# A change to a kernel

A Trainium2 kernel in raw Bass. Each change is traced through the code before it is run; then its result is given, and at the end why.

## The inputs

From the reference program:

~~~python
D_MODEL = 1024
BATCH = 1
SEQ = 256
DEPTH = 1
SC_WIDTH = D_MODEL // 4
SC_GROUPS = 4
SC_KERNEL = 3
SB_HEAD_DIM = 64
SB_HEADS = (D_MODEL // 4) // SB_HEAD_DIM
SB_WIDTH = SB_HEADS * SB_HEAD_DIM
SB_BLOCK = 128
SSM_INNER = D_MODEL // 2
SSM_HEAD_DIM = 64
SSM_HEADS = SSM_INNER // SSM_HEAD_DIM
SSM_GROUPS = 2
SSM_STATE = 64
SSM_CONV = 4
SSM_CHUNK = 256
SSM_CONV_DIM = SSM_INNER + 2 * SSM_GROUPS * SSM_STATE
N_BRANCH = 3
FFN_HIDDEN = -(-8 * D_MODEL // (3 * 256)) * 256
NORM_EPS = 1e-6
N_MOD = 6
PROJ_SIZES = (SC_WIDTH, SC_WIDTH, SC_WIDTH,
              SB_WIDTH, SB_WIDTH, SB_WIDTH,
              SSM_INNER, SSM_CONV_DIM, SSM_HEADS,
              D_MODEL, D_MODEL, D_MODEL)
IN_PROJ = sum(PROJ_SIZES)
MIX_WIDTH = D_MODEL
ATTN_WIDTH = MIX_WIDTH // 2
POOL_WIDTH = MIX_WIDTH - ATTN_WIDTH
N_HEADS = 8
HEAD_DIM = ATTN_WIDTH // N_HEADS
DILATED_BRANCHES = ((128, 1), (512, 4), (2048, 16))
MAX_SPAN = 2048
Q_BLOCK = 128
POOL_WINDOWS = (2, 4, 8, 16)
def setup_inputs(seed=0):
    out = dict(first_inputs(seed))
    for name, value in second_inputs(seed + 1).items():
        if name != "x":
            out[name + "_2"] = value
    return out
def setup_inputs(seed=0):
    import zlib
    import numpy as np
    out = dict(_drawn_inputs(seed))
    spreads = {}
    factors = {'ssm_conv_b': 8.0,
     'ssm_d': 6.394,
     'ssm_norm_w': 4.662,
     'b_ada_2': 5.412,
     'norm1_g_2': 5.341,
     'pool_scale_2': 3.599,
     'norm2_g_2': 3.697}
    for name, (base, spread) in spreads.items():
        noise = np.random.default_rng([zlib.crc32(name.encode()), seed]).standard_normal(out[name].shape)
        drawn = base * np.exp(spread * noise) if base else spread * noise
        out[name] = __import__('jax').numpy.asarray(drawn.astype(out[name].dtype))
    for name, factor in factors.items():
        out[name] = (out[name] * factor).astype(out[name].dtype)
    return out
~~~

## The kernel

This version passes the check below. Parts that the changes do not touch are left out, as marked.

~~~python
from contextlib import ExitStack
import numpy as np
import concourse.bass as bass
from concourse import mybir
ALU = mybir.AluOpType
ACT = mybir.ActivationFunctionType
F32 = mybir.dt.float32
F32R = mybir.dt.float32r
U32 = mybir.dt.uint32
X = mybir.AxisListType.X
P = 128
D = 1024
T = 256
NT = T // P
KC = D // P
UNIT = 2048
RING = 3
# ... lines 18 to 20 left out
TOPK = 16
# ... lines 22 to 30 left out
ORDER = [("xbc", j) for j in range(3)] + [("sc", j) for j in range(3)] + [("qk", 0), ("qk", 1), ("v", 0)]
# ... lines 32 to 39 left out
AT = {name: n for n, name in enumerate(ORDER)}
UNITS = len(ORDER)
# ... lines 42 to 51 stand in the diff
    if n < LATE_AT:
        return n - EARLY_ROWS
# ... lines 54 to 62 left out
    last = EXPERTS_EACH - FEW
# ... lines 64 to 76 left out
SMALL_N = _at
def build(nc, stream, mod_w, small, x, band, final_g, experts, out):
# ... lines 79 to 85 stand in the diff
        def rounded(name, host, at, *dims):
            t = nc.alloc_sbuf_tensor_at(name, [P, int(np.prod(dims))], F32R, offset=start[host] + 4 * at)
            return cut(t, 0, *dims)
        def cut(t, at, *dims):
            n = int(np.prod(dims))
            v = t[:, at:at + n]
            if len(dims) == 2:
                return v.rearrange("p (a b) -> p a b", a=dims[0])
            if len(dims) == 3:
                return v.rearrange("p (a b c) -> p a b c", a=dims[0], b=dims[1])
            return v
        ring = sb("ring", RING * UNIT)
        mod_ring = sb("mod_ring", 2 * UNIT)
        gate_area = sb("gate_area", 24 * T)
# ... lines 100 to 104 left out
        xn = sb("xn", NT * D)[:, :].rearrange("p (t d) -> p t d", t=NT)
        hT_flat = sb("hT", KC * T)
        hT = hT_flat[:, :].rearrange("p (k t) -> p k t", k=KC)
        mT_flat = sb("mT", KC * T)
        mT = mT_flat[:, :].rearrange("p (k t) -> p k t", k=KC)
        diag = sb("diag", D)
        gate_row = sb("gate_row", D)
        spare = sb("spare", UNIT)
# ... lines 113 to 115 left out
        cols = sb("cols", 64)
        stat = sb("stat", 64)
        dtb = sb("dtb", 192)
        ps = ctx.enter_context(nc.psum_tensor("ps", [P, 8, 512], F32))
        BM, BX = 2, 7
        B3 = 3
# ... lines 122 to 124 left out
        slot = [cut(ring, s * UNIT, UNIT) for s in range(RING)]
        gates = cut(gate_area, 0, 24, T)
# ... lines 127 to 147 left out
        sc = cut(areaA, 3090, 6, T)
        cx = cut(areaA, 4626, 2, T + 2)
        ya = cut(areaA, 5142, 2, T)
        qk = cut(areaA, 5654, 4, T)
        v1 = cut(areaA, 6678, NT, T)
        zg = cut(areaA, 7190, 4, T)
        sbl = cut(areaB, 0, 4, 384)
        sba = cut(areaB, 1536, 4, 384)
# ... lines 156 to 163 left out
        hid = cut(areaA, 512, 2, T)
        hid_h, hid_l = rounded("hid_h", "areaA", 1024, 2, T), rounded("hid_l", "areaA", 512, 2, T)
# ... lines 166 to 171 stand in the diff
        band_sb = cut(areaA, 4096, NT, 4, T)
        pooled = cut(areaA, 6144, 4, T)
# ... lines 174 to 200 left out
        w_in = [sem(f"w_in{s}") for s in range(RING)]
        unit_done = sem("unit_done")
# ... lines 203 to 207 left out
        evac = sem("evac")
        diag_ready, row_mm, row_ready = sem("diag_ready"), sem("row_mm"), sem("row_ready")
        dt_mm, dt_lin, dt_exp, dt_one, dt_log, a_exp, a_ready = (
            sem("dt_mm"), sem("dt_lin"), sem("dt_exp"), sem("dt_one"), sem("dt_log"), sem("a_exp"), sem("a_ready"))
        conv_done, xbc_ready = sem("conv_done"), sem("xbc_ready")
        sb_z, sb_log, sb_lk, sb_sum, sb_arg, sb_att, sb_out, sb_y = (
            sem("sb_z"), sem("sb_log"), sem("sb_lk"), sem("sb_sum"), sem("sb_arg"), sem("sb_att"), sem("sb_out"),
# ... lines 215 to 221 left out
        res_done = sem("res_done")
        silu_done, hid_ready, hid_step = sem("silu_done"), sem("hid_ready"), sem("hid_step")
# ... lines 224 to 229 stand in the diff
        at_read = sem("at_read")
        pool_mm, pool_ev, pool_out, pool_y = sem("pool_mm"), sem("pool_ev"), sem("pool_out"), sem("pool_y")
# ... lines 232 to 241 left out
        mod_early_in = [sem(f"mod_early_in{n}") for n in range(MOD_EARLY)]
        mod_summed, mod_used, mod_read = sem("mod_summed"), sem("mod_used"), sem("mod_read")
# ... lines 244 to 246 left out
        class Steps:
# ... lines 248 to 252 left out
            def wait(self, back=0):
                self.eng.wait_ge(self.s, self.n - back)
        block = ctx.enter_context(nc.Block())
        @block.sync
        def _(sp):
            n_c, n_late = SMALL["c2"][1], SMALL["pool_w"][0]
            sp.dma_start(sm[:, 0:n_c], small[:, 0:n_c]).then_inc(c_in, 16)
            def load_pair(j):
                for m in (2 * j, 2 * j + 1):
                    sp.dma_start(mod_place(m), mod_w[m]).then_inc(mod_arrived(m)[0], 16)
            def first_load(s):
                sp.dma_start(slot[s], stream[s]).then_inc(w_in[s], 16)
            load_pair(0)
            sp.dma_start(x_sb, x).then_inc(x_in, 16)
            sp.dma_start(sm[:, n_c:n_late], small[:, n_c:n_late]).then_inc(small_in, 16)
            load_pair(1)
            load_pair(2)
            first_load(0)
# ... lines 271 to 277 stand in the diff
                    sp.wait_ge(lo_pool, RING * i + (s - RING + 1 - SPLIT0))
                else:
                    sp.wait_ge(unit_done, RING * i + (s - RING + 1))
# ... lines 281 to 287 stand in the diff
                load(edge, s, RING * edge + s >= SPLIT0 + RING)
            with sp.Fori(edge + 1, edge2) as i:
                for s in range(RING):
# ... lines 291 to 295 left out
            sp.wait_ge(out_ready, 1)
            sp.dma_start(out[0:P, :], xn[:, 0, :]).then_inc(out_done, 16)
            for b in range(2):
                sp.wait_ge(out_ready, 2 + b)
                sp.dma_start(out[P:2 * P, 512 * b:512 * b + 512], xn[:, 1, 512 * b:512 * b + 512]).then_inc(out_done, 16)
            sp.wait_ge(out_done, 48)
        @block.tensor
        def _(pe):
# ... lines 304 to 310 stand in the diff
                    if m < MOD_EARLY and not columns:
                        at = 8 * (m % 2) + 2 * (m // 2) + b
                        o = ps[:, early_bank(m // 2), at:at + 1]
                    else:
                        o = columns[b] if columns else ps[:, BM, 2 * m + b:2 * m + b + 1]
                    at = T * sum_place(m) + b * P
# ... lines 317 to 319 left out
            def mod_units(*ms):
                for m in ms:
                    pe.wait_ge(mod_summed, m + 1)
                    if m in MOD_READS:
                        pe.wait_ge(mod_read, MOD_EARLY // 2 + MOD_READS.index(m))
                    elif m in (4, 6):
                        pe.wait_ge(mod_read, (1, 3)[m // 2 - 2])
                    mod_sum_over_partitions(m)
            def gemm_T(w, bank, rhs, new=None):
                for b in range(2):
                    for k in range(KC):
                        if new is not None and b == 0:
                            hT_chunk(new, k)
                        at = (b * KC + k) * P
                        last = mm(ps[:, bank, b * T:(b + 1) * T], w[:, at:at + P], rhs[:, k, :],
                                  start=(k == 0), stop=(k == KC - 1))
                return last
# ... lines 337 to 341 left out
            def mm3(o, lhs, rhs, start, stop, **kw):
                mm(o, lhs[1], rhs[0], start=start, stop=False, **kw)
                mm(o, lhs[0], rhs[1], start=False, stop=False, **kw)
                return mm(o, lhs[0], rhs[0], start=False, stop=stop, **kw)
            hT_parts = (hT_h, hT_l)
            def gemm3_T(w, bank, new=None):
                for b in range(2):
                    for k in range(KC):
                        if new is not None and b == 0:
                            hT_chunk(new, k)
                        at = (b * KC + k) * P
# ... lines 353 to 356 left out
            def bank_free():
                n = evacs[0]
                evacs[0] += 1
# ... lines 360 to 368 stand in the diff
                    for k in range(KC):
                        last = nc.tensor.transpose(ps[:, B3 + k // 2, (k % 2) * T + t * P:(k % 2) * T + (t + 1) * P],
                                                   xn[:, t, k * P:(k + 1) * P], c_("ident"))
# ... lines 372 to 392 left out
            def wide(kind, j, lhs, late_first=False):
                w = arrived(kind, j)
                bank = B3 + 2 * (j // 2)
                for t in range(NT):
                    for k in range(4):
                        kk = 4 * (j % 2) + k
                        last = mm(ps[:, bank + t, :], lhs[:, kk, t * P:(t + 1) * P], w[:, 512 * k:512 * k + 512],
                                  start=(kk == (4 if late_first else 0)), stop=(kk == (3 if late_first else KC - 1)),
                                  skip_group_check=late_first)
                last.then_inc(unit_done, 1)
# ... lines 403 to 406 left out
            def xbc_part(j, *ks):
                w = arrived("xbc", j)
                for b in range(2):
                    for k in ks:
                        pe.wait_ge(hT_act, k + 1)
                        at = (b * KC + k) * P
                        last = mm(ps[:, (0, 1, BX)[j], b * T:(b + 1) * T], w[:, at:at + P], hT[:, k, :],
                                  start=(k == 0 and b == 0), stop=(k == KC - 1), skip_group_check=True)
                if KC - 1 in ks:
                    last.then_inc(unit_done, 1)
# ... lines 417 to 423 left out
            mod_units(6, 7)
            xbc_part(2, 2, 3, 4, 5)
# ... lines 426 to 448 stand in the diff
                q, k = qk[r, h // 2, :], qk[r, 2 + h // 2, :]
                if part == 0:
# ... lines 451 to 456 stand in the diff
            last.then_inc(sb_z, 1)
            for j in range(2):
                proj_T("z", j)
            for j in range(12):
                proj_T("gl", j)
                if j == 3:
                    mod_units(*range(8, 12))
                if j == 2:
                    pe.wait_ge(sb_lk, 1)
                    for h in range(4):
                        sb_scores(h, 0, False)
                        mm(ps[:, B3 + h, P:T], c_("ones"), sbl[:, h, T:T + P], start=False, stop=False)
                        mm(ps[:, B3 + h, 0:T], c_("suffix"), sbl[:, h, 0:T], start=False, stop=True)
# ... lines 470 to 481 left out
                if j == 5:
                    pe.wait_ge(a_ready, 1)
                    pe.wait_ge(x_tok_ready, NT)
                    acs = ps[:, BX, 0:16]
# ... lines 486 to 491 stand in the diff
                    pe.wait_ge(evac, 9)
                    for h in range(4):
                        r = slice(64 * (h % 2), 64 * (h % 2) + 64)
                        o = ps[r, BX, (h // 2) * T:(h // 2) * T + T]
                        mm(o, v1[:, 0, 64 * h:64 * h + 64], sba[:, h, 0:T], start=True, stop=True)
                        last = mm(o[:, P:T], v1[:, 1, 64 * h:64 * h + 64], sba[:, h, T:T + P], start=False, stop=True,
                                  skip_group_check=True)
# ... lines 499 to 501 left out
                    for h in range(8):
                        o = ps[:, B3 + h // 2, (h % 2) * T:(h % 2) * T + T]
                        mm(o, a_rep[:, h, :], sm[:, lo:lo + T], start=True, stop=True)
# ... lines 505 to 511 stand in the diff
                        r = slice(64 * g, 64 * g + 64)
                        mm(ps[:, B3 + g, 0:T], xbc[r, 4, 0:P], xbc[r, 5, :], start=True, stop=True)
                        last = mm(ps[:, B3 + g, T:T + P], xbc[r, 4, P:T], xbc[r, 5, P:T], start=True, stop=True)
                    last.then_inc(bc_mm, 1)
                if j == 8:
                    pe.wait_ge(w_ready, 16)
                    for h in range(8):
# ... lines 519 to 522 left out
                        last = mm(o[:, P:T], x_tok[:, 1, 64 * h:64 * h + 64], decay[:, h, T:T + P], start=False, stop=True,
                                  skip_group_check=True)
# ... lines 525 to 536 left out
            for j in range(4):
                if j == 1:
                    pe.wait_ge(yms, 1)
                    pe.wait_ge(evac, 23)
# ... lines 541 to 544 left out
                at = 0
# ... lines 546 to 561 left out
            def down(w, first, final):
                for f in range(2):
                    for t in range(NT):
                        for n in range(2):
                            cols_f = slice(f * D + 512 * n, f * D + 512 * n + 512)
                            last = mm3(ps[:, B3 + 2 * n + t, :],
                                       [v[:, f, t * P:(t + 1) * P] for v in (hid_h, hid_l)],
                                       [v[:, cols_f] for v in w], first and f == 0, final and f == 1,
                                       skip_group_check=True)
# ... lines 571 to 771 left out
        def _(act):
# ... lines 773 to 786 left out
            def hT_part(n):
                for k in range(KC) if n == 0 else (0, 1, 4, 5):
                    act.wait_ge(x_T, KC // 2 * n + k // 2 + 1)
                    src = ps[:, B3 + k // 2, (k % 2) * T:(k % 2) * T + T]
# ... lines 791 to 796 stand in the diff
                act.wait_ge(col_ready, 15)
                for k in range(KC):
# ... lines 799 to 810 stand in the diff
            def half_copy(n, h, half):
                act.wait_ge(row_mm, 2 * n + h + 1)
                A(half, ps[:, BX, :], ACT.Identity).then_inc(row_ready, 1)
# ... lines 814 to 818 left out
            A(cols[:, 48:64], c_("c", 0, 16), ACT.Silu).then_inc(c_silu, 1)
            act.wait_ge(x_in, 16)
            squares(0, [x_sb[:, t, :] for t in range(NT)], [xn[:, t, :] for t in range(NT)])
            square_root(0, 2)
# ... lines 823 to 844 stand in the diff
            step.wait()
# ... lines 846 to 866 stand in the diff
                if j == 6:
# ... lines 868 to 878 left out
            act.wait_ge(unit_done, DONE("wo", 3))
# ... lines 880 to 886 left out
            for f in range(2):
                act.wait_ge(unit_done, DONE("gu", f))
                A(sg[:, f, :], ps[:, f, 0:T], ACT.Silu).then_inc(silu_done, 1)
                split_hi(SPLIT0 + 3 + f)
            with act.Fori(1, PAIRS) as i:
                for f in range(2):
                    act.wait_ge(unit_done, 3 * i + (AT["gu", 2 + f] - 3 + 1))
                    act.wait_ge(hid_ready, 2 * i + (f - 1))
                    A(sg[:, f, :], ps[:, f, 0:T], ACT.Silu).then_inc(silu_done, 1)
# ... lines 896 to 900 left out
            act.wait_ge(unit_done, DONE("dn", PAIRS - 1))
# ... lines 902 to 918 left out
            def att_exp(b):
                act.wait_ge(at_max, b + 1)
                for n in range(4):
                    for t, (lo, hi) in enumerate(((0, P), (P, 384))):
                        A(pnrm[:, n, lo:hi], pexp[:, n, lo:hi], ACT.Exp, scale=0.125,
                          bias=stat[:, 4 * t + n:4 * t + n + 1]).then_inc(at_exp, 1)
# ... lines 925 to 943 left out
            for g in range(4):
                A(mT[:, 4 + g, :], flat_ps[:, g * T:(g + 1) * T], ACT.Identity,
                  scale=c_("pool_scale", g, g + 1)).then_inc(act_step if g < 3 else pool_y, 1)
# ... lines 947 to 982 left out
            def gate_exp(n):
                act.wait_ge(top_v, n + 1)
                v = gate_h[0][:, n, :] if n < 2 else gate_h[(n - 1) % 2]
                A(v, v, ACT.Exp).then_inc(top_exp, 1)
# ... lines 987 to 996 left out
            for g in range(HEADS * GROUPS):
# ... lines 998 to 1004 left out
                if g == HEADS * GROUPS - 2:
                    act.wait_ge(res_done, NT * 3 + 1)
                    A(xn[:, 0, :], x_sb[:, 0, :], ACT.Square, accum_out=stat[:, 16:17]).then_inc(sq_sum, 1)
# ... lines 1008 to 1016 left out
        def _(pool):
            def load_mods(m0, m1):
                with pool.Fori(m0 // 2, m1 // 2) as i:
                    for n in range(2):
                        pool.wait_ge(mod_summed, 2 * i + (n - 1))
                        pool.sem_inc(pool_go, 1)
# ... lines 1023 to 1029 stand in the diff
                pool.dma_start(cut(mod_ring, (m % 2) * UNIT, UNIT),
                               mod_w[bass.ds(i * 2 + m, 1)].rearrange("o p n -> p (o n)")).then_inc(mod_in[m % 2], 16)
            def split_lo(u, i=0):
                s = u % RING
                pool.wait_ge(hi_ready, i * RING + (u - SPLIT0 + 1))
                nc.gpsimd.tensor_tensor(w_lo[s][:, HALF:], slot[s][:, HALF:], w_hi[s][:, HALF:].bitcast(F32),
                                        ALU.subtract).then_inc(lo_pool, 1)
            def hT_split(n):
                for m, k in enumerate((0, 1, 4, 5)):
# ... lines 1039 to 1044 stand in the diff
            split_lo(SPLIT0 + 2)
            split_lo(SPLIT0 + 3)
# ... lines 1047 to 1060 left out
            for n in range(EXPERTS_EACH):
# ... lines 1062 to 1066 left out
                if n == LATE_AT:
                    pool.wait_ge(unit_done, DONE("wq", HEADS - 1))
# ... lines 1069 to 1074 left out
        def _(dve):
# ... lines 1076 to 1096 left out
            def hT_part(n):
                dve.wait_ge(col_ready, (8, 10, 11, 15)[n])
                for k in (2, 3, 6, 7):
                    dve.wait_ge(x_T, KC // 2 * n + k // 2 + 1)
                    src = ps[:, B3 + k // 2, (k % 2) * T:(k % 2) * T + T]
                    scale, bias = (cols[:, c + k:c + k + 1] for c in (16 * n, 16 * n + 8))
# ... lines 1103 to 1129 left out
            def mod_units(m0, m1, between=None):
                for m in range(m0, m1, 2):
                    if m == 0:
                        dve.wait_ge(c_silu, 1)
                    elif m >= 4:
                        dve.wait_ge(mod_used, m - 2 if m < MOD_EARLY else max(MOD_EARLY, m - 6))
                    for n in range(2):
                        dve.wait_ge(*mod_arrived(m + n))
                    vec = cols[:, 48 + 8 * (m // 24):56 + 8 * (m // 24)]
                    for at, ins in enumerate(mod_products([mod_place(m), mod_place(m + 1)], sum_place(m), vec,
                                                          step.wait)):
                        step(ins)
                        if at == 7 and between:
                            between()
            def early_columns(j):
                dve.wait_ge(small_in, 16)
                dve.wait_ge(mod_used, 2 * j + 2)
                here, bias, summed = (v.rearrange("p (g c) -> p g c", g=2)[:, :, 2 * j:2 * j + 2]
                                      for v in (modT[:, 0:16], c_("mod_b", 0, 16), ps[:, early_bank(j), 0:16]))
                V.tensor_tensor(here, summed, bias, ALU.add).then_inc(mod_read, 1)
# ... lines 1150 to 1153 left out
                V.tensor_copy(cols[:, 8 + 2 * j:10 + 2 * j], modT[:, 2 * j:2 * j + 2]).then_inc(col_ready, 1)
            def modulation(m0, m1):
# ... lines 1156 to 1158 left out
                dve.wait_ge(mod_read, MOD_EARLY // 2 + MOD_READS.index(m1))
# ... lines 1160 to 1166 left out
            def residual(n, r, rows):
                dve.wait_ge(row_ready, rows)
                for t in range(NT):
# ... lines 1170 to 1177 left out
                    step.wait()
                    V.tensor_tensor(x_sb[:, t, :], x_sb[:, t, :], xn[:, t, :], ALU.add).then_inc(res_done, 1)
            step(V.memset(xbc_raw[:, :, 0:3], 0.0))
            step(V.memset(cx[:, :, 0:2], 0.0))
            mod_units(0, 2)
            normalise(0, rstd(0, 1))
# ... lines 1184 to 1191 stand in the diff
                            dve.wait_ge(evac, b // 2 + 1)
                        step(V.tensor_scalar(xbc[:, b, :], xbc_raw[:, b, 0:T], w, None, ALU.mult))
                    else:
                        step.wait(5)
                        ins = V.scalar_tensor_tensor(out=xbc[:, b, :], in0=xbc_raw[:, b, k:k + T], scalar=w,
                                                     in1=xbc[:, b, :], op0=ALU.mult, op1=ALU.add)
                        if k < 3:
# ... lines 1199 to 1217 stand in the diff
            step(V.scalar_tensor_tensor(out=dtb[:, 128:144], in0=u, scalar=-1.0, in1=e, op0=ALU.add,
                                        op1=ALU.subtract))
            step(V.reciprocal(dtb[:, 144:160], u))
            step.wait()
# ... lines 1222 to 1224 left out
            dve.wait_ge(dt_lin, 2)
            step(V.tensor_tensor(lin, lin, l, ALU.add))
            step.wait()
            step(V.tensor_tensor(dt, lin, dtb[:, 160:176], ALU.add))
            step.wait()
            dve.wait_ge(a_exp, 1)
            V.scalar_tensor_tensor(out=a.rearrange("p (t h) -> p t h", t=NT),
                                   in0=dt.rearrange("p (t h) -> p t h", t=NT), scalar=-1.0,
# ... lines 1233 to 1238 stand in the diff
            step.wait()
            for k in range(3):
                for b in range(2):
# ... lines 1242 to 1244 left out
                    else:
                        step.wait(1)
                        step(V.scalar_tensor_tensor(out=ya[:, b, :], in0=cx[:, b, k:k + T], scalar=w,
# ... lines 1248 to 1254 stand in the diff
                step(V.scalar_tensor_tensor(out=sbl[:, h, :], in0=ps[:, B3 + h, 0:384], scalar=0.0,
                                            in1=sbl[:, h, :], op0=ALU.max, op1=ALU.add))
            step.wait()
# ... lines 1258 to 1270 stand in the diff
            for h in range(8):
                col = ps[:, B3 + h // 2, (h % 2) * T:(h % 2) * T + T]
                V.scalar_tensor_tensor(out=decay[:, h, 0:T], in0=col, scalar=dtb[:, 176 + h:177 + h],
                                       in1=c_("ssm_bias", 0, T), op0=ALU.subtract, op1=ALU.add).then_inc(dec_arg, 1)
# ... lines 1275 to 1280 stand in the diff
                    dve.wait_ge(dec_exp, h // 4 + 1)
                for t, (lo, hi) in enumerate(((0, T), (T, 384))):
# ... lines 1283 to 1289 stand in the diff
                                            in1=ps[:, B3 + 2 + b // 2, (b % 2) * T:(b % 2) * T + T],
                                            op0=ALU.mult, op1=ALU.add))
            step.wait()
# ... lines 1293 to 1301 stand in the diff
            for b in range(4):
# ... lines 1303 to 1306 left out
            step.wait()
# ... lines 1308 to 1310 left out
            step.wait()
            spread(0, modT[:, 16:24])
# ... lines 1313 to 1319 stand in the diff
                    dve.wait_ge(evac, 23)
                banks = (3, 4, 5) if j % 2 == 0 else (6, 7, 0)
                pr = prod[3 * (j % 2):3 * (j % 2) + 3]
                for n in range(3):
                    step(V.tensor_tensor(pr[n], ps[:, banks[n], :].rearrange("p (b t) -> p b t", b=2),
                                         gates[:, 8 * n + 2 * j:8 * n + 2 * j + 2, :], ALU.mult))
                step.wait()
# ... lines 1327 to 1333 stand in the diff
            dve.wait_ge(res_done, 2)
            normalise(1, rstd(2, 1))
# ... lines 1336 to 1349 left out
            with dve.Fori(1, PAIRS) as i:
                split_lo(SPLIT0 + 5 - 3, i)
                dve.wait_ge(unit_done, 3 * i + (AT["dn", 0] - 3 + 1))
# ... lines 1353 to 1368 left out
            step.wait()
# ... lines 1370 to 1662 left out
    w_in = f["w_in"]
    at = np.cumsum([0, 768, 256, 256, 256, 512, 768, 8, 3072])
# ... lines 1665 to 1680 left out
    stream = np.stack([kinds[kind][j] for kind, j in ORDER])
# ... lines 1682 to 1715 left out
~~~

## The check

Each version is built for the chip and then run in the instruction-level simulator with its race detector on. The run must end, and the outputs must be finite and agree with the reference within bounds. A version can fail by a data race, a semaphore race, a deadlock, NaN or inf, wrong values, a read of memory that it has not written, or a refusal by the build. The simulator fills memory that was never written with NaN and refuses most reads of bytes that still belong to an earlier tile. The race detector takes semaphore waits and drains, with what follows from them, as order. Queue order serves between TensorE's matmuls and transposes, except in the row-tile case below; on another engine it does not order a compute instruction's write after an earlier compute instruction's read, whatever the distance. It also counts as data races, when nothing orders them, two engines on one PSUM bank and 32-partition quadrant, reads included; two matmuls from different row tiles of one tiling mode into one bank and quadrant; and two Pool instructions in which different Q7 cores both read or both write the same 16 partitions, the cores being counted from each operand's start partition. A wait on an engine's compute instruction covers its earlier compute instructions. Most reads of SBUF or PSUM bytes last written under another tensor's name are refused, padding included.

## Change 1, to the kernel above

~~~diff
--- before.py
+++ after.py
@@ -42,10 +42,15 @@
 SPLIT0 = AT["gu", 0]
 SPLITS = AT["wo2", 1] - SPLIT0
 HALF = 3 * UNIT // 4
+FIRST, EARLY_END = AT["sc", 0], AT["br", 0]
+MIDDLE = UNIT // 2
 MODS = 48
 MOD_EARLY = 8
 MOD_FRONT = 28
 MOD_READS = [8, 20, 48]
+POOL_LOADS = {7: 10, 9: 12, 10: 14, 13: 16, 14: 18, 16: 20, 18: 22, 22: 24}
+def ring_count(u):
+    return 16 * (u // RING + 1) if u < RING else 16 * (u // RING)
 def DONE(kind, j):
     return AT[kind, j] + 1
 def row_before(n):
@@ -79,7 +84,7 @@
     with ExitStack() as ctx:
         start = {}
         def sb(name, n, dt=F32):
-            start[name] = nc.sbuf_base
+            start[name] = -(-nc.sbuf_base // 32) * 32
             return ctx.enter_context(nc.sbuf_tensor(name, [P, n], dt))
         def sem(name):
             return ctx.enter_context(nc.semaphore(name))
@@ -166,6 +171,15 @@
         w_hi = [rounded(f"w_hi{s}", "gate_area", s * UNIT, UNIT) for s in range(RING)]
         w_lo = [rounded(f"w_lo{s}", "areaB", s * UNIT, UNIT) for s in range(RING)]
         hT_h, hT_l = rounded("hT_h", "mT", 0, KC, T), rounded("hT_l", "hT", 0, KC, T)
+        early_hi = [rounded("hi_spare", "spare", 0, UNIT), rounded("hi_xn", "xn", 0, UNIT),
+                    rounded("hi_diag", "diag", 0, UNIT)]
+        ring_lo = [rounded(f"ring_lo{s}", "ring", s * UNIT, UNIT) for s in range(RING)]
+        def early_slot(u):
+            return cut(gate_area, (u - FIRST) * UNIT, UNIT) if u < FIRST + RING else slot[u % RING]
+        def early_low(u):
+            return w_hi[u - FIRST] if u < FIRST + RING else ring_lo[u % RING]
+        def early_high(u):
+            return early_hi[u % RING]
         qk2 = cut(areaA, 0, 8, T)
         v2 = cut(areaA, 2048, NT, 512)
         u2 = cut(areaA, 3072, NT, 512)
@@ -224,6 +238,9 @@
         hi_ready = sem("hi_ready")
         lo_dve, lo_pool = sem("lo_dve"), sem("lo_pool")
         hTh_act, hT_lo = sem("hTh_act"), sem("hT_lo")
+        w_in_gate = [sem(f"w_in_gate{s}") for s in range(RING)]
+        early_hi_ready, early_lo_dve, early_lo_pool = sem("early_hi_ready"), sem("early_lo_dve"), sem("early_lo_pool")
+        hTh_first, hTl_dve, hTl_pool = sem("hTh_first"), sem("hTl_dve"), sem("hTl_pool")
         at_s, at_max, at_exp, at_p, at_T, at_pT, at_pv, at_o = (
             sem("at_s"), sem("at_max"), sem("at_exp"), sem("at_p"), sem("at_T"), sem("at_pT"), sem("at_pv"),
             sem("at_o"))
@@ -271,7 +288,13 @@
             first_load(1)
             load_pair(3)
             first_load(2)
+            for s in range(RING):
+                sp.wait_ge(mod_summed, 3 + s)
+                sp.dma_start(early_slot(FIRST + s), stream[FIRST + s]).then_inc(w_in_gate[s], 16)
             sp.dma_start(sm[:, n_late:], small[:, n_late:]).then_inc(late_in, 16)
+            for s in range(RING):
+                sp.wait_ge(unit_done, s + 1)
+                sp.dma_start(slot[s], stream[FIRST + RING + s]).then_inc(w_in[s], 16)
             def load(i, s, split):
                 if split:
                     sp.wait_ge(lo_dve, RING * i + (s - RING + 1 - SPLIT0))
@@ -281,7 +304,7 @@
                 sp.dma_start(slot[s], stream[bass.ds(RING * i + s, 1)].rearrange("o p n -> p (o n)"))\
                     .then_inc(w_in[s], 16)
             edge, edge2 = (SPLIT0 + RING) // RING, (SPLIT0 + SPLITS + RING) // RING
-            with sp.Fori(1, edge) as i:
+            with sp.Fori(3, edge) as i:
                 for s in range(RING):
                     load(i, s, False)
             for s in range(RING):
@@ -304,7 +327,7 @@
             mm = nc.tensor.matmul
             def arrived(kind, j):
                 u = AT[kind, j]
-                pe.wait_ge(w_in[u % RING], 16 * (u // RING + 1))
+                pe.wait_ge(w_in[u % RING], ring_count(u))
                 return slot[u % RING]
             def mod_sum_over_partitions(m, columns=None):
                 for b in range(2):
@@ -360,9 +383,40 @@
                 if n >= 2:
                     pe.wait_ge(evac, n - 1)
                 return n % 2
+            def early_half(u, b):
+                if b == 0:
+                    pe.wait_ge(early_lo_dve, u - FIRST + 1)
+                else:
+                    pe.wait_ge(early_lo_pool, u - FIRST + 1)
             def proj_T(kind, j):
-                w = arrived(kind, j)
-                gemm_T(w, bank_free(), hT).then_inc(unit_done, 1)
+                u, bank = AT[kind, j], bank_free()
+                w = early_high(u), early_low(u)
+                for b in range(2):
+                    early_half(u, b)
+                    for k in range(KC):
+                        at = (b * KC + k) * P
+                        last = mm3(ps[:, bank, b * T:(b + 1) * T], [v[:, at:at + P] for v in w],
+                                   [v[:, k, :] for v in hT_parts], k == 0, k == KC - 1)
+                last.then_inc(unit_done, 1)
+            def proj_first():
+                bank = bank_free()
+                w = early_high(FIRST), early_low(FIRST)
+                pe.wait_ge(hTh_first, KC)
+                for b in range(2):
+                    early_half(FIRST, b)
+                    for k in range(KC):
+                        at = (b * KC + k) * P
+                        for n in range(2):
+                            mm(ps[:, bank, b * T:(b + 1) * T], w[n][:, at:at + P], hT_h[:, k, :],
+                               start=(b == 0 and k == 0 and n == 0), stop=False, skip_group_check=True)
+                pe.wait_ge(hTl_dve, 4)
+                pe.wait_ge(hTl_pool, 4)
+                for b in range(2):
+                    for k in range(KC):
+                        at = (b * KC + k) * P
+                        last = mm(ps[:, bank, b * T:(b + 1) * T], w[0][:, at:at + P], hT_l[:, k, :],
+                                  start=False, stop=(k == KC - 1), skip_group_check=True)
+                last.then_inc(unit_done, 1)
             def transposes(n):
                 for t in range(NT):
                     pe.wait_ge(xn_ready, NT * n + t + 1)
@@ -426,23 +480,25 @@
             for j in range(3):
                 xbc_part(j, 6, 7)
             evacs[0] = 3
-            proj_T("sc", 0)
-            pe.wait_ge(evac, 3)
+            pe.wait_ge(hTh_first, 2)
             for t in range(NT):
                 for k in range(KC):
-                    last = mm(ps[:, BX, 8 * t:8 * t + 8], hT[:, k, t * P:(t + 1) * P],
+                    last = mm(ps[:, B3, 8 * t:8 * t + 8], hT[:, k, t * P:(t + 1) * P],
                               c_("w_dt", 8 * k, 8 * k + 8), start=(k == 0), stop=(k == KC - 1))
             last.then_inc(dt_mm, 1)
+            proj_first()
             for j in range(1, 3):
                 proj_T("sc", j)
             for j in range(2):
                 proj_T("qk", j)
-            w = arrived("v", 0)
             bank = bank_free()
+            w = early_high(AT["v", 0]), early_low(AT["v", 0])
             for t in range(NT):
                 for k in range(KC):
-                    last = mm(ps[:, bank, t * T:(t + 1) * T], hT[:, k, t * P:(t + 1) * P], w[:, k * T:(k + 1) * T],
-                              start=(k == 0), stop=(k == KC - 1))
+                    if t == 0 and k % 4 == 0:
+                        early_half(AT["v", 0], k // 4)
+                    last = mm3(ps[:, bank, t * T:(t + 1) * T], [v[:, k, t * P:(t + 1) * P] for v in hT_parts],
+                               [v[:, k * T:(k + 1) * T] for v in w], k == 0, k == KC - 1)
             last.then_inc(unit_done, 1)
             def sb_scores(h, part, stop):
                 r = slice(64 * (h % 2), 64 * (h % 2) + 64)
@@ -451,6 +507,7 @@
                     return mm(ps[:, B3 + h, 0:T], k[:, 0:P], q[:, :], start=True, stop=stop)
                 return mm(ps[:, B3 + h, T:T + P], k[:, P:T], q[:, P:T], start=True, stop=stop)
             pe.wait_ge(evac, 8)
+            pe.wait_ge(dt_lin, 1)
             for h in range(4):
                 sb_scores(h, 0, True)
                 last = sb_scores(h, 1, True)
@@ -486,6 +543,7 @@
                     mm(acs[:, 0:8], c_("tri"), dtb[:, 16:24], start=True, stop=True)
                     mm(acs[:, 8:16], c_("ones"), dtb[:, 16:24], start=True, stop=False)
                     mm(acs[:, 8:16], c_("tri"), dtb[:, 24:32], start=False, stop=True).then_inc(acs_col_mm, 1)
+                    mod_units(*range(12, 16))
                 if j == 6:
                     pe.wait_ge(acs_read, 1)
                     pe.wait_ge(sb_att, 1)
@@ -505,7 +563,6 @@
                         last = mm(o[:, P:T], a_rep[:, 8 + h, :], c_("tri"), start=False, stop=True,
                                   skip_group_check=True)
                     last.then_inc(acs_mm, 1)
-                    mod_units(*range(12, 16))
                 if j == 7:
                     pe.wait_ge(dec_arg, 16)
                     for g in range(2):
@@ -791,6 +848,10 @@
                     act.wait_ge(col_ready, 2 * (k // 2) + 2 if n == 0 else (8, 10, 11, 15)[n])
                     scale, bias = (cols[:, c + k:c + k + 1] for c in (16 * n, 16 * n + 8))
                     A(hT[:, k, :], src, ACT.Identity, scale=scale, bias=bias).then_inc(hT_act, 1)
+                    if n == 0 and k % 2:
+                        for m in (k - 1, k):
+                            A(hT_h[:, m, :], ps[:, B3 + k // 2, (m % 2) * T:(m % 2) * T + T], ACT.Identity,
+                              scale=cols[:, m:m + 1], bias=cols[:, 8 + m:9 + m]).then_inc(hTh_first, 1)
                     if n in (1, 2):
                         A(hT_h[:, k, :], src, ACT.Identity, scale=scale, bias=bias).then_inc(hTh_act, 1)
             def hT_tile(t):
@@ -799,12 +860,20 @@
                     act.wait_ge(x_T, KC // 2 * (3 + t) + 2 * (k // 4) + 2)
                     A(hT[:, k, t * P:(t + 1) * P], ps[:, B3 + t + 2 * (k // 4), (k % 4) * P:(k % 4 + 1) * P],
                       ACT.Identity, scale=cols[:, 48 + k:49 + k], bias=cols[:, 56 + k:57 + k]).then_inc(hT_act, 1)
+            def early_split(u):
+                if u < FIRST + RING:
+                    act.wait_ge(w_in_gate[u - FIRST], 16)
+                else:
+                    act.wait_ge(w_in[u % RING], ring_count(u))
+                    act.wait_ge(unit_done, u - RING + 1)
+                for half in (slice(0, MIDDLE), slice(MIDDLE, UNIT)):
+                    A(early_high(u)[:, half], early_slot(u)[:, half], ACT.Identity).then_inc(early_hi_ready, 1)
             def copy_out(kind, j, dst, func=ACT.Identity, scale=1.0, bank=0, w=512):
                 act.wait_ge(unit_done, DONE(kind, j))
                 src = ps[:, bank, :].rearrange("p (b t) -> p b t", b=2)
                 A(dst, src, func, scale=scale).then_inc(evac, 1)
             def split_hi(u, i=0):
-                act.wait_ge(w_in[u % RING], i * 16 + 16 * (u // RING + 1))
+                act.wait_ge(w_in[u % RING], i * 16 + ring_count(u))
                 if u >= SPLIT0 + RING:
                     act.wait_ge(unit_done, i * RING + (u - RING + 1))
                 A(w_hi[u % RING], slot[u % RING], ACT.Identity).then_inc(hi_ready, 1)
@@ -823,22 +892,37 @@
             act.wait_ge(small_in, 16)
             A(dtb[:, 32:40], c_("a_log"), ACT.Exp).then_inc(a_exp, 1)
             hT_part(0)
-            n = 0
-            for j in range(3):
+            def xbc_out(j):
                 copy_out("xbc", j, xbc_raw[:, 2 * j:2 * j + 2, 3:], bank=(0, 1, BX)[j])
-                n += 1
-            for j in range(3):
-                copy_out("sc", j, sc[:, 2 * j:2 * j + 2, :], bank=n % 2)
-                n += 1
+            def sc_out(j):
+                copy_out("sc", j, sc[:, 2 * j:2 * j + 2, :], bank=(AT["sc", j]) % 2)
+            def qk_out(j):
+                copy_out("qk", j, qk[:, 2 * j:2 * j + 2, :], scale=(0.125 if j == 0 else 1.0), bank=AT["qk", j] % 2)
+            def z_out(j):
+                copy_out("z", j, zg[:, 2 * j:2 * j + 2, :], func=ACT.Silu, bank=AT["z", j] % 2)
+            def gl_out(j):
+                copy_out("gl", j, gates[:, 2 * j:2 * j + 2, :], func=ACT.Sigmoid, bank=AT["gl", j] % 2)
+            early_split(3)
+            xbc_out(0)
+            early_split(4)
+            xbc_out(1)
+            xbc_out(2)
+            early_split(5)
+            sc_out(0)
+            early_split(6)
             act.wait_ge(dt_lin, 2)
             A(dtb[:, 64:80], dtb[:, 48:64], ACT.Exp, scale=-1.0).then_inc(dt_exp, 1)
             act.wait_ge(dt_one, 1)
             A(dtb[:, 96:112], dtb[:, 80:96], ACT.Ln).then_inc(dt_log, 1)
-            for j in range(2):
-                copy_out("qk", j, qk[:, 2 * j:2 * j + 2, :], scale=(0.125 if j == 0 else 1.0), bank=n % 2)
-                n += 1
-            copy_out("v", 0, v1, bank=n % 2)
-            n += 1
+            sc_out(1)
+            early_split(7)
+            sc_out(2)
+            early_split(8)
+            qk_out(0)
+            early_split(9)
+            qk_out(1)
+            early_split(10)
+            copy_out("v", 0, v1, bank=AT["v", 0] % 2)
             z4 = ps[:, B3:B3 + 4, 0:384]
             act.wait_ge(sb_z, 1)
             step(A(sbl, z4, ACT.Abs))
@@ -846,21 +930,24 @@
             step(A(sbl, sbl, ACT.Exp, scale=-1.0))
             step.wait()
             A(sbl, sbl, ACT.Ln, bias=1.0).then_inc(sb_log, 1)
+            early_split(11)
+            z_out(0)
             for b in range(6):
                 act.wait_ge(conv_done, b + 1)
                 A(xbc[:, b, :], xbc[:, b, :], ACT.Silu, bias=c_("ssm_b", b, b + 1)).then_inc(xbc_ready, 1)
-            for j in range(2):
-                copy_out("z", j, zg[:, 2 * j:2 * j + 2, :], func=ACT.Silu, bank=n % 2)
-                n += 1
+            z_out(1)
+            early_split(12)
             for j in range(12):
-                copy_out("gl", j, gates[:, 2 * j:2 * j + 2, :], func=ACT.Sigmoid, bank=n % 2)
-                n += 1
+                gl_out(j)
+                if AT["gl", j] + 2 < EARLY_END:
+                    early_split(AT["gl", j] + 2)
                 if j == 4:
-                    act.wait_ge(sb_arg, 1)
-                    A(sba, sba, ACT.Exp).then_inc(sb_att, 1)
                     for t in range(NT):
                         act.wait_ge(xs_T, t + 1)
                         A(x_tok[:, t, :], ps[:, BX, :], ACT.Identity).then_inc(x_tok_ready, 1)
+                if j == 3:
+                    act.wait_ge(sb_arg, 1)
+                    A(sba, sba, ACT.Exp).then_inc(sb_att, 1)
                 if j == 6:
                     act.wait_ge(sb_out, 1)
                     A(yb, ps[:, BX, :].rearrange("p (b t) -> p b t", b=2), ACT.Identity).then_inc(sb_y, 1)
@@ -1023,7 +1110,6 @@
                         pool.dma_start(cut(mod_ring, n * UNIT, UNIT),
                                        mod_w[bass.ds(2 * i + n, 1)].rearrange("o p n -> p (o n)"))\
                             .then_inc(mod_in[n], 16)
-            load_mods(MOD_EARLY, MOD_FRONT + 2)
             def load_mod(m, i=0):
                 pool.wait_ge(mod_summed, i * 2 + (m - 1))
                 pool.sem_inc(pool_go, 1)
@@ -1039,6 +1125,26 @@
                     pool.wait_ge(hTh_act, 4 * (n - 1) + m + 1)
                     nc.gpsimd.tensor_tensor(hT_l[:, k, :], hT[:, k, :], hT_h[:, k, :].bitcast(F32),
                                             ALU.subtract).then_inc(hT_lo, 1)
+            def early_lo(u):
+                pool.wait_ge(early_hi_ready, 2 * (u - FIRST) + 2)
+                nc.gpsimd.tensor_tensor(early_low(u)[:, MIDDLE:], early_slot(u)[:, MIDDLE:],
+                                        early_high(u)[:, MIDDLE:].bitcast(F32), ALU.subtract).then_inc(early_lo_pool, 1)
+            load_mod(8)
+            load_mod(9)
+            early_lo(3)
+            early_lo(4)
+            pool.wait_ge(dt_mm, 1)
+            pool.wait_ge(hTh_first, KC)
+            for k in (0, 1, 4, 5):
+                nc.gpsimd.tensor_tensor(hT_l[:, k, :], hT[:, k, :], hT_h[:, k, :].bitcast(F32), ALU.subtract)\
+                    .then_inc(hTl_pool, 1)
+            for u in range(5, EARLY_END):
+                early_lo(u)
+                if u in POOL_LOADS:
+                    load_mod(POOL_LOADS[u])
+                    load_mod(POOL_LOADS[u] + 1)
+            for m in range(26, MOD_FRONT + 2):
+                load_mod(m)
             split_lo(SPLIT0)
             split_lo(SPLIT0 + 1)
             hT_split(1)
@@ -1184,8 +1290,12 @@
             for m in range(1, MOD_EARLY // 2):
                 mod_units(2 * m, 2 * m + 2, lambda: early_columns(m - 1))
             early_columns(MOD_EARLY // 2 - 1)
-            for k in range(4):
-                for b in range(6):
+            def early_lo(unit):
+                dve.wait_ge(early_hi_ready, 2 * (unit - FIRST) + 1)
+                V.tensor_tensor(early_low(unit)[:, 0:MIDDLE], early_slot(unit)[:, 0:MIDDLE],
+                                early_high(unit)[:, 0:MIDDLE].bitcast(F32), ALU.subtract).then_inc(early_lo_dve, 1)
+            def conv_taps(k, blocks):
+                for b in blocks:
                     w = c_("ssm_w", 4 * b + k, 4 * b + k + 1)
                     if k == 0:
                         if b % 2 == 0:
@@ -1199,19 +1309,30 @@
                             step(ins)
                         else:
                             ins.then_inc(conv_done, 1)
-                if k == 2:
-                    step.wait()
             dt, a, ea = dtb[:, 0:16], dtb[:, 16:32], dtb[:, 32:40]
             mag, e, u, l, lin = dtb[:, 48:64], dtb[:, 64:80], dtb[:, 80:96], dtb[:, 96:112], dtb[:, 112:128]
+            conv_taps(0, (0, 1))
+            early_lo(3)
+            conv_taps(0, (2, 3, 4, 5))
+            early_lo(4)
             dve.wait_ge(dt_mm, 1)
+            dve.wait_ge(hTh_first, KC)
+            for k in (2, 3, 6, 7):
+                V.tensor_tensor(hT_l[:, k, :], hT[:, k, :], hT_h[:, k, :].bitcast(F32), ALU.subtract).then_inc(hTl_dve, 1)
             step(V.tensor_tensor(lin.rearrange("p (t h) -> p t h", t=NT),
-                                 ps[:, BX, 0:16].rearrange("p (t h) -> p t h", t=NT),
+                                 ps[:, B3, 0:16].rearrange("p (t h) -> p t h", t=NT),
                                  c_("dt_b").unsqueeze(1).to_broadcast([P, NT, 8]), ALU.add))
             step.wait()
             V.scalar_tensor_tensor(out=mag, in0=lin, scalar=-1.0, in1=lin, op0=ALU.mult, op1=ALU.max)\
                 .then_inc(dt_lin, 1)
             V.tensor_scalar(lin, lin, 0.0, None, ALU.max).then_inc(dt_lin, 1)
-            mod_units(8, 10)
+            conv_taps(1, range(6))
+            early_lo(5)
+            conv_taps(2, range(6))
+            step.wait()
+            conv_taps(3, range(6))
+            early_lo(6)
+            mod_units(8, 10, lambda: early_lo(7))
             dve.wait_ge(dt_exp, 1)
             V.tensor_scalar(u, e, 1.0, None, ALU.add).then_inc(dt_one, 1)
             dve.wait_ge(dt_one, 1)
@@ -1233,6 +1354,7 @@
                                    in1=ea.unsqueeze(1).to_broadcast([P, NT, 8]), op0=ALU.mult, op1=ALU.mult)\
                 .then_inc(a_ready, 1)
             dve.wait_ge(a_ready, 1)
+            early_lo(8)
             V.tensor_copy(a_rep, a.unsqueeze(2).to_broadcast([P, 16, P])).then_inc(a_ready, 1)
             dve.wait_ge(evac, 6)
             step(V.tensor_tensor(cx[:, :, 2:], sc[:, 2:4, :], sc[:, 4:6, :], ALU.mult))
@@ -1248,7 +1370,9 @@
                                                     in1=ya[:, b, :], op0=ALU.mult, op1=ALU.add))
             step.wait()
             V.tensor_tensor(ya, ya, sc[:, 0:2, :], ALU.mult).then_inc(ya_ready, 1)
-            mod_units(10, 12)
+            mod_units(10, 12, lambda: early_lo(9))
+            early_lo(10)
+            mod_units(12, 14)
             z4 = ps[:, B3:B3 + 4, 0:384]
             dve.wait_ge(sb_log, 1)
             for h in range(4):
@@ -1258,13 +1382,20 @@
             dve.wait_ge(late_in, 16)
             V.tensor_tensor(sbl, sbl, c_("sb_keep").unsqueeze(1).to_broadcast([P, 4, 384]), ALU.mult)\
                 .then_inc(sb_lk, 1)
-            mod_units(12, 16)
+            early_lo(11)
+            early_lo(12)
+            mod_units(14, 16, lambda: early_lo(13))
+            mod_units(16, 18, lambda: early_lo(14))
             dve.wait_ge(sb_sum, 1)
             V.tensor_tensor(sba, z4, c_("sb_bias").unsqueeze(1).to_broadcast([P, 4, 384]), ALU.add)\
                 .then_inc(sb_arg, 1)
-            mod_units(16, 20)
+            early_lo(15)
+            mod_units(18, 20)
+            early_lo(16)
+            early_lo(17)
             dve.wait_ge(acs_col_mm, 1)
             V.tensor_copy(dtb[:, 176:192], ps[:, BX, 0:16]).then_inc(acs_read, 1)
+            early_lo(18)
             mod_units(20, 22)
             dve.wait_ge(acs_mm, 1)
             dve.wait_ge(acs_read, 1)
@@ -1275,6 +1406,7 @@
                 V.scalar_tensor_tensor(out=decay[:, h, T:384], in0=col[:, P:T], scalar=dtb[:, 184 + h:185 + h],
                                        in1=c_("ssm_bias", T, 384), op0=ALU.subtract, op1=ALU.add)\
                     .then_inc(dec_arg, 1)
+            early_lo(19)
             dve.wait_ge(bc_mm, 1)
             for h in range(8):
                 if h % 4 == 0:
@@ -1283,7 +1415,7 @@
                     V.scalar_tensor_tensor(out=decay[:, h, lo:hi], in0=decay[:, h, lo:hi],
                                            scalar=dt[:, 8 * t + h:8 * t + h + 1], in1=ps[:, B3 + h // 4, lo:hi],
                                            op0=ALU.mult, op1=ALU.mult).then_inc(w_ready, 1)
-            mod_units(22, 24)
+            early_lo(20)
             dve.wait_ge(y_mm, 1)
             for b in range(4):
                 step(V.scalar_tensor_tensor(out=yc[:, b, :], in0=xbc[:, b, :], scalar=c_("ssm_d", b, b + 1),
@@ -1293,9 +1425,11 @@
             step(V.tensor_tensor(yc, yc, zg, ALU.mult))
             step.wait()
             V.tensor_tensor(ysq, yc, yc, ALU.mult).then_inc(ysq_ready, 1)
+            early_lo(21)
             dve.wait_ge(ysum_mm, 1)
             V.tensor_scalar(ysq[:, 0:2, :], ps[:, BX, :].rearrange("p (b t) -> p b t", b=2), 1.0 / (2 * P), EPS, ALU.mult,
                             ALU.add).then_inc(yms, 1)
+            early_lo(22)
             dve.wait_ge(yroot, 1)
             step(V.reciprocal(ysq[:, 0:2, :], ysq[:, 0:2, :]))
             step.wait()
@@ -1313,7 +1447,7 @@
             step(V.scalar_tensor_tensor(out=cols[:, 16:24], in0=modT[:, 32:40], scalar=1.0, in1=c_("g_pre_ffn"),
                                         op0=ALU.add, op1=ALU.mult))
             V.tensor_copy(cols[:, 24:32], modT[:, 24:32]).then_inc(col_ready, 2)
-            mod_units(24, 26)
+            mod_units(22, 24)
             for j in range(4):
                 dve.wait_ge(unit_done, DONE("br", j))
                 if j == 0:
@@ -1327,7 +1461,7 @@
                 step(V.tensor_tensor(pr[0], pr[0], pr[1], ALU.add))
                 step.wait()
                 V.tensor_tensor(mT[:, 2 * j:2 * j + 2, :], pr[0], pr[2], ALU.add).then_inc(merged, 1)
-            mod_units(26, MOD_FRONT)
+            mod_units(24, MOD_FRONT)
             split_lo(SPLIT0)
             split_lo(SPLIT0 + 1)
             residual(0, rstd(1, 2), 2)
~~~

### Trace

1. Hunks in order.
   - Constants: `FIRST` = 3, `EARLY_END` = AT["br", 0], `MIDDLE` = 1024, `POOL_LOADS` and `ring_count`.
   - `start` is rounded up to 32.
   - New F32R names lie over spare, xn, diag (with gate_row) and ring; `early_slot`/`early_low`/`early_high` choose among them.
   - New semaphores: `w_in_gate`, `early_hi_ready`, `early_lo_dve`, `early_lo_pool`, `hTh_first`, `hTl_dve`, `hTl_pool`.
   - SP loads units 3-5 into gate_area and 6-8 into the ring; its loop starts at 3.
   - PE: `arrived` uses `ring_count`; `proj_T`, `proj_first` and v become three-product matmuls; dt moves from bank BX to bank B3; `mod_units(12..15)` moves from j == 6 to j == 5.
   - ACT: `hT_part(0)` also writes hT_h; `early_split` is interleaved with the copies; the sba Exp moves to j == 3.
   - Pool: single mod loads between `early_lo` calls.
   - DVE: `conv_taps`, `early_lo` and `mod_units` are re-interleaved.

2. Unit numbers. ORDER begins xbc 0-2, sc 3-5, qk 6-7, v 8. The calls `early_split(9)` to `early_split(12)` and `AT["gl", j] + 2` fit z 9-10 and gl 11-22. The DVE calls of `early_lo` run 3 to 22, and Pool's run 3, 4, then `range(5, EARLY_END)`.

3. Do the ring counts hold? Slot 0 receives unit 0 (16), unit 6 (32), then unit 9 in the loop at i = 3 (48). `ring_count` gives 16, 32, 48. The loop's wait at i = 3, s = 0 is unit_done ≥ 9 + (0 - 2) = 7, which is unit 6 done, so PE has finished with ring_lo0 before the DMA overwrites it. The numbers match.

4. Is the in-place low part ordered? ACT bumps `early_hi_ready` once per half. DVE waits for 2(u-3)+1 and touches 0:1024; Pool waits for 2(u-3)+2 and touches 1024:2048. ACT's read of each half precedes the write over it. The high buffer u % 3 is rewritten after `act.wait_ge(unit_done, u - RING + 1)`, so its previous unit is done. That is sound.

5. Is B3 free for dt? PE waits `hTh_first` ≥ 2, which follows ACT's four reads of the k = 0 and 1 halves of bank 3. DVE reads `ps[:, B3, 0:16]`, and PE waits `dt_lin` ≥ 1 before the scores write bank 3. The read precedes that increment through `step.wait()`. Bank 3 closes at that wait.

6. Is hT_l allowed to overwrite hT? DVE and Pool both wait `dt_mm` and `hTh_first` ≥ 8. The xbc matmuls precede dt on PE, where matmuls finish in program order by the Trainium skill's TensorE page, so all reads of hT are over. Line `dve.wait_ge(dt_mm, 1)` answers it.

7. Now the progress of the queues from the start.
   - ACT after `hT_part(0)`: split 3, xbc 0, split 4, xbc 1, xbc 2, split 5, `sc_out(0)`, split 6.
   - DVE: taps 0 of blocks 0 and 1, `early_lo(3)`, remaining taps 0, `early_lo(4)`, then the four hT_l parts.
   - Pool loads mods 8 and 9 after mod_summed 7 and 8, then does `early_lo(3)`, `early_lo(4)` and its hT_l parts.
   - PE gets its inputs for `proj_first`, so unit 3 finishes and unit_done reaches 4. `sc_out(0)` and `early_split(6)` (w_in[0] ≥ 32, unit_done ≥ 4) go through.
   - After split 6, `early_hi_ready` stands at 4 units × 2 = 8.

8. ACT goes on with
   `act.wait_ge(dt_lin, 2)`, the Exp that bumps `dt_exp`, then
   `act.wait_ge(dt_one, 1)`, the Ln, `sc_out(1)` and only then `early_split(7)`.
   DVE has bumped `dt_lin` twice before its second set of taps, so `dt_exp` is reached. The next thing ACT needs is `dt_one`.

9. DVE after `dt_lin`: `conv_taps(1, range(6))`, `early_lo(5)` (needs 5, has 8), taps 2 and 3, `early_lo(6)` (needs 2·3+1 = 7, has 8), then
   `mod_units(8, 10, lambda: early_lo(7))`. Only after it stand
   `dve.wait_ge(dt_exp, 1)` and `V.tensor_scalar(u, e, 1.0, None, ALU.add).then_inc(dt_one, 1)`.
   The lambda runs at `if at == 7 and between:`. Its first line is `dve.wait_ge(early_hi_ready, 2 * (unit - FIRST) + 1)` = 2·4+1 = 9.

10. Can 9 be reached otherwise? The printed increments of `early_hi_ready` are only the two in each `early_split`. Counts 9 and 10 belong to split 7, behind ACT's wait on `dt_one`. The printed increment of `dt_one` is the one DVE instruction after `mod_units(8, 10, ...)`. So DVE waits for ACT's split 7, and ACT waits for DVE's `dt_one`. The Trainium skill's PSUM page describes the ScalarE and VectorE queues as strict FIFO, so neither passes its own wait. The cycle is closed.

11. Could `between` never be called, because `mod_products` yields too few steps? Its body is left out. The early columns depend on the same call: `mod_units(2 * m, 2 * m + 2, lambda: early_columns(m - 1))` supplies the first `col_ready` increments, without which the passing version would not run. If it were skipped, `early_lo_dve` would lose an increment and PE's wait for the last early unit would stall anyway. Both readings stop.

12. Remaining places. The later pairs are beyond the stop. gl_out writes gates over w_hi bytes of units 3-5, long consumed. The diag overlay is last read for unit 20; `gl_out(9)` waits unit_done 21 before split 22, and DVE's `early_lo(22)` follows that before `spread(0, ...)`. Whether spare or mT holds something else early is in left-out lines.

13. Weighing: the ACT/DVE cycle between `dt_one` and `early_hi_ready` ≥ 9 is independent of timing and comes early in the run. No earlier race was found in the printed lines. The forecast is that the run stops with both engines waiting: a deadlock.

Verdict before the run: it deadlocks (chance of passing: 4 in 100).

### Result

The version deadlocked.

~~~text
DeadlockException: Deadlock detected!
simulate(): machine quiescent with 20 timeline(s) still parked — deadlock:
  core 0 I-3726: parked on SemWait { wait: SyncWait { sync_type: semaphore, id: 128, ant_name: Some("dt_one"), wait_mode: sem_ge_imm, wait_value: Some(1), wait_reg: None }, receive_overhead_ns: 8 }
  core 0 I-4459: parked on SemWait { wait: SyncWait { sync_type: semaphore, id: 169, ant_name: Some("early_hi_ready"), wait_mode: sem_ge_imm, wait_value: Some(10), wait_reg: None }, receive_overhead_ns: 35 }
  core 0 I-547: parked on SemWait { wait: SyncWait { sync_type: semaphore, id: 121, ant_name: Some("evac"), wait_mode: sem_ge_imm, wait_value: Some(5), wait_reg: None }, receive_overhead_ns: 12 }
  core 0 I-5916: parked on SemWait { wait: SyncWait { sync_type: semaphore, id: 169, ant_name: Some("early_hi_ready"), wait_mode: sem_ge_imm, wait_value: Some(9), wait_reg: None }, receive_overhead_ns: 7 }
[cut]
~~~

## Trying a fix

Steps 9 and 10 found it: I-3726 is ACT at `dt_one` 1, I-5916 is DVE at `early_hi_ready` 9, I-4459 is Pool at 10. The same slip recurs: `mod_units(16, 18, ...)` needs `mod_used` 10, which PE likely supplies only after unit 14, which needs `early_lo(14)`.

~~~diff
--- before.py
+++ after.py
@@ -1333,7 +1333,7 @@
             conv_taps(3, range(6))
             early_lo(6)
-            mod_units(8, 10, lambda: early_lo(7))
             dve.wait_ge(dt_exp, 1)
             V.tensor_scalar(u, e, 1.0, None, ALU.add).then_inc(dt_one, 1)
+            mod_units(8, 10, lambda: early_lo(7))
             dve.wait_ge(dt_one, 1)
             step(V.scalar_tensor_tensor(out=dtb[:, 128:144], in0=u, scalar=-1.0, in1=e, op0=ALU.add,
@@ -1386,5 +1386,6 @@
             early_lo(12)
             mod_units(14, 16, lambda: early_lo(13))
-            mod_units(16, 18, lambda: early_lo(14))
+            early_lo(14)
+            mod_units(16, 18)
             dve.wait_ge(sb_sum, 1)
             V.tensor_tensor(sba, z4, c_("sb_bias").unsqueeze(1).to_broadcast([P, 4, 384]), ALU.add)\
~~~

ACT gets `dt_one` before DVE asks for split 7, and unit 14 gets its low half before DVE asks for `mod_used` 10. Both moves keep every operand, wait and increment. Followed through unit 22, the printed waits then resolve. The risk is in left-out lines: where PE issues `ysum_mm` and the later mod sums, or a data race that the stop hid on the overlaid buffers. Chance of passing: 73 in 100.

The patched version passed the check.

The run confirms that the patched version completes and passes the check; it was not run on a chip. The patch cures the cycle at `dt_one`. Whether the second hunk was needed is not proven: no run tested it alone, and the left-out increments of `mod_used` were guessed. It gives up doing `early_lo(14)` inside `mod_units(16, 18)`. By the printed waits, ACT's wait for `dt_one` could instead stand after `early_split(8)`.

## Why change 1 failed

The deciding rule comes from the Trainium skill's PSUM page: ScalarE and VectorE queues are strict FIFO. Before the change, DVE's `mod_units(8, 10)` had no callback and waited for no split by ACT, so standing ahead of `dt_one` was harmless. Likewise the units needed no low half from DVE, so `mod_units(16, 20)` could wait for PE's sums. With waits in the code closed in a ring, a chip would hang too.

The trace in hindsight. The forecast was right. Steps 8 to 10 decided it: ACT holds split 7 behind `dt_one`, and DVE holds `dt_one` behind the callback's wait. Step 11 rested on the left-out body of `mod_products`; the parked wait at 9 settles that the callback runs. Step 12 passed over "The later pairs" and so did not reach the likely second cycle at unit 14. The first run could not show that cycle, and the patched version moved both places at once, so its pass does not show it either.

To carry over. When work is interleaved into in-order engine queues, list for each wait the increments still queued behind any engine's current wait, callbacks included, and recount the value reached there; then repeat the trace past the first cycle found.
